# A change to a kernel

A Trainium2 kernel in raw Bass. Each change is traced through the code before it is run; then its result is given, and at the end why.

## The inputs

From the reference program:

~~~python
D_MODEL = 1024
BATCH = 1
SEQ = 512
DEPTH = 1
CONV_DIM = D_MODEL
CONV_KERNEL = 31
SSM_EXPAND = 2
SSM_DIM = SSM_EXPAND * D_MODEL
SSM_HEAD_DIM = 64
SSM_HEADS = SSM_DIM // SSM_HEAD_DIM
SSM_GROUPS = 4
SSM_STATE = 128
SSM_CONV = 4
SSM_CHUNK = 128
SSM_BC = 2 * SSM_GROUPS * SSM_STATE
FFN_DIM = 2816
FFN_CONV = 3
DN_ALPHA = (2 * DEPTH) ** 0.25
DN_BETA = (8 * DEPTH) ** -0.25
LN_EPS = 1e-5
RMS_EPS = 1e-5
IN_SIZES = (2 * CONV_DIM, SSM_DIM, SSM_DIM + SSM_BC, SSM_HEADS, D_MODEL, D_MODEL)
IN_DIM = sum(IN_SIZES)
DEPTH_2 = 2
N_META = 16
MIX_WIDTH = D_MODEL
ATTN_WIDTH = MIX_WIDTH // 2
CONV_WIDTH = MIX_WIDTH - ATTN_WIDTH
HEAD_DIM = 64
N_Q_HEADS = ATTN_WIDTH // HEAD_DIM
N_KV_HEADS = 2
GROUP = N_Q_HEADS // N_KV_HEADS
KV_WIDTH = N_KV_HEADS * HEAD_DIM
CONV_GROUPS = 8
CONV_K = 3
WINDOW = 128
BLOCK = 128
LEAD_PAD = BLOCK - N_META
ROPE_THETA = 500000.0
ROT_DIM = HEAD_DIM // 4
D_FF = 4 * D_MODEL
IN_WIDTH = ATTN_WIDTH + 2 * KV_WIDTH + 3 * CONV_WIDTH
def setup_inputs(seed=0):
    out = dict(first_inputs(seed))
    for name, value in second_inputs(seed + 1).items():
        if name != "x":
            out[name + "_2"] = value
    return out
def setup_inputs(seed=0):
    import zlib
    import numpy as np
    out = dict(_drawn_inputs(seed))
    spreads = {}
    factors = {'conv_dw_b': 4.177,
     'conv_ln_g': 3.74,
     'conv_ln_b': 7.72,
     'ssm_conv_b': 6.191,
     'ssm_d': 6.994,
     'ssm_norm_w': 3.715,
     'ffn_dw_b': 6.411,
     'sinks_2': 8.0}
    for name, (base, spread) in spreads.items():
        noise = np.random.default_rng([zlib.crc32(name.encode()), seed]).standard_normal(out[name].shape)
        drawn = base * np.exp(spread * noise) if base else spread * noise
        out[name] = __import__('jax').numpy.asarray(drawn.astype(out[name].dtype))
    for name, factor in factors.items():
        out[name] = (out[name] * factor).astype(out[name].dtype)
    return out
~~~

## The kernel

This version passes the check below. Parts that the changes do not touch are left out, as marked.

~~~python
import math
from contextlib import ExitStack
import numpy as np
import concourse.bass as bass
from concourse import mybir
F32 = mybir.dt.float32
F32R = mybir.dt.float32r
ALU = mybir.AluOpType
ACT = mybir.ActivationFunctionType
AX_X = mybir.AxisListType.X
P = 128
D = 1024
KD = D // P
T = 512
SSM = 2 * D
HEADS, HEAD_P = SSM // 64, 64
GROUPS, STATE, CHUNK = 4, 128, 128
CHUNKS = T // CHUNK
# ... lines 19 to 32 left out
X_PARTS = 4
DT_AT = 6
META = 16
L = T + META
# ... lines 37 to 45 left out
ROT, THETA = 16, 500000.0
NEG = -1.0e30
UNIT = 16 * P
# ... lines 49 to 70 left out
WORK, _ = make_plan(True)
# ... lines 72 to 79 left out
SOURCE = _source()
# ... lines 81 to 93 left out
NCOLS = _place_cols()
# ... lines 95 to 98 left out
def build(nc, xT, metaT, wstream, cols_d, heads_d, const1_d, const2_d, acs_d, outT):
    ctx = ExitStack()
    with ctx:
        sems = {}
        def sem(name):
            sems[name] = ctx.enter_context(nc.semaphore(name))
            return sems[name]
# ... lines 106 to 110 left out
        const1 = fixed("const1", N1)
        cols = fixed("cols", NCOLS + 8)
        scrap = iter(8 * [cols[:, NCOLS + j:NCOLS + j + 1] for j in range(8)])
        raw = [fixed(f"raw{s}", UNIT) for s in range(2)]
        whi = [fixed(f"whi{s}", UNIT, F32R) for s in range(2)]
        wlo = [fixed(f"wlo{s}", UNIT, F32R) for s in range(2)]
        ahi = fixed("ahi", KD * L, F32R)
        alo = fixed("alo", KD * L, F32R)
        mu, std, rstd = (nc.alloc_sbuf_tensor_at(name, [P, L], F32, offset=top[0] + 4 * L * j)
# ... lines 120 to 125 left out
        TB = 4 * T
        H0 = (R_END - R - 4 * KD * L) // 256 * 256
        x_in = at("x_in", 32 * TB, KD * T)
# ... lines 129 to 142 left out
        dtt = [at(f"dtt{s}", ssd0 + s * TB, T, parts=32) for s in range(8)]
        heads = at("heads", ssd0 + 31 * TB, 8, parts=32)
        yn_lo = at("yn_lo", 0, XT * T, F32R)
        yn_hi = at("yn_hi", 16 * TB, XT * T, F32R)
        VW = T + TAPS - 1
# ... lines 148 to 151 left out
        t0 = ssd0 + 16 * TB
        sumsq = [std, rstd, at("sumsq2", t0, T), at("sumsq3", t0 + TB, T)]
        rst = at("rst", t0, T)
        ring = [at(f"ring{s}", t0 + s * TB, T) for s in range(2)]
        ysq = [at(f"ysq{s}", t0 + (4 + s) * TB, T) for s in range(2)]
        ysq4 = [at(f"ysq4{s}", ssd0 + b * TB, T) for s, b in enumerate((4, 5, 6, 11))]
# ... lines 158 to 163 stand in the diff
        gb = at("gb", ssd0 + 8 * TB, KD * T)
        ga = at("ga", 8 * TB, KD * T)
        chi = at("chi", 16 * TB, KD * T, F32R)
        clo = at("clo", 0, KD * T, F32R)
        mixhi = at("mixhi", 24 * TB, KD * T, F32R)
        mixlo = at("mixlo", v0, KD * T, F32R)
# ... lines 170 to 211 left out
        PS = ctx.enter_context(nc.psum_tensor("PS", [P, 8 * 512], F32))
        def bank(b, n=512, off=0, parts=P):
            return PS[0:parts, b * 512 + off:b * 512 + off + n]
        def wide(b):
            return PS[:, b * 512:(b + 2) * 512].rearrange("p (a c) -> p a c", a=2)[:, :, 0:HALF]
        class Span:
# ... lines 218 to 222 left out
            def half(self, t, k, h, stride=L):
                c = k * stride + self.first * (stride == L) + h * self.n // 2
                return t[:, c:c + self.n // 2]
            def cols(self, t, h):
                return t[:, h * self.n // 2:(h + 1) * self.n // 2]
            def fit(self, ap):
                return split2(ap) if self.parts == 2 else ap
            def psum(self, b):
                return wide(b) if self.parts == 2 else bank(b)
            def tile(self, slot, m):
                return self.psum((slot * 2 + m) * self.parts)
        every = Span(True)
        def split_banks(stage, span, u):
            if span.parts == 2:
# ... lines 237 to 246 left out
        def keys(b):
            return (1,) if b == 0 else (0, 1)
        def split2(ap):
            return ap.rearrange("p (a c) -> p a c", a=2)
        def col(name, k):
            a = COLS[name][0]
# ... lines 253 to 263 stand in the diff
        unit_done, tile0_done = sem("unit_done"), sem("tile0_done")
        psum_free = [sem(f"psum_free{s}") for s in range(2)]
        out_done = sem("out_done")
        turn = {"pool": sem("turn_pool")}
        class Counter:
            def __init__(self, s, base=0):
                self.sem, self.base = s, base
        def norm_sems(name, what="pe act dve hi lo"):
            return {a: sem(f"{name}_{a}") for a in what.split()}
        def after(eng, counter, value):
            eng.wait_ge(counter.sem, value + counter.base)
        n_in, n_conv, n_1, n_2 = ({a: Counter(s) for a, s in norm_sems(name).items()}
# ... lines 276 to 288 left out
        xin_ok, vout_ok = sem("xin_ok"), sem("vout_ok")
# ... lines 290 to 319 left out
        def square_read(n, k):
            return (n is n_2) * (KD - 2) + max(k, 1)
        def centred(k, pe_odd):
            return k + 1 + (0 if pe_odd else max(k - 1, 0))
        def summed(pe_odd):
            return KD + (0 if pe_odd else KD)
# ... lines 326 to 335 left out
                eng.sem_inc(turn[who])
        def units(stage, body, first=0, end=None):
            for u in range(first, stage.n if end is None else end):
                body(u // 2, u % 2)
        @block.sync
        def _(sp):
# ... lines 342 to 352 stand in the diff
            with sp.Fori((WORK["gate_b"].u0 + 1) // 2, UNITS // 2) as i:
                for s in range(2):
                    sp.wait_ge(lo_ready, 2 * i + s - 1)
                    sp.dma_start(raw[s][:, :], wstream[bass.ds(2 * i + s, 1)].rearrange("a p n -> (a p) n")
                                 ).then_inc(raw_in[s], 16)
            for u in range(UNITS // 2 * 2, UNITS):
                sp.wait_ge(lo_ready, u - 1)
                sp.dma_start(raw[u % 2][:, :], wstream[u]).then_inc(raw_in[u % 2], 16)
            last = span_of(LAYERS - 1)
            for h in range(2):
                for k in range(KD):
                    after(sp, layers[-1]["n_mpost"]["dve"], h * KD + k + 1)
                    sp.dma_start(outT[:, k, h * T // 2:(h + 1) * T // 2], last.half(hres, k, h)).then_inc(out_done, 16)
            sp.wait_ge(out_done, 32 * KD)
        @block.gpsimd
        def _(pool):
            def low(u):
                pool.wait_ge(hi_ready, u + 1)
# ... lines 371 to 376 stand in the diff
                    hold(pool, zs_ok, 2 * g + (j // 2 + 1), "pool")
                    t = cut(xbc, g * (GP * T) + j * T, T)
                    nc.gpsimd.tensor_tensor(t, t, zs[j][:, :], ALU.mult).then_inc(yg_ok, 1)
                for j in range(GP):
                    gated(j)
            def add_squares(n, span):
                a = acc2[:, 0:span.n]
                for k in range(1, KD):
                    after(pool, n["sq"], k + 1)
                    nc.gpsimd.drain()
                    nc.gpsimd.tensor_tensor(a, sq3[0][:, 0:span.n] if k == 1 else a, sq3[k % 2][:, 0:span.n], ALU.add
# ... lines 388 to 392 left out
        def _(pe):
            def passes(out, w, blk, hi, lo, first, last):
                wh, wl = (t[:, blk * P:(blk + 1) * P] for t in w)
                n = len(out)
                for o, h in zip(out, hi):
                    nc.tensor.matmul(o, wh, h, start=first, stop=False)
                for o, h in zip(out, lo):
# ... lines 400 to 403 left out
            def claim(stage, i, s):
                hold(pe, lo_ready, stage.u0 + s + 1 + 2 * i, "pe")
                hold(pe, psum_free[stage.slot(s)], stage.used(i, s), "pe")
            def tile(stage, hi, lo, width, parts, s, m, ks, base=None, stride=None, first=0):
                slot = stage.slot(s)
                base = slot * 2 * parts if base is None else base
                out = [bank(base + m * parts + h, width) for h in range(parts)]
                for k in ks:
                    cs = [k * (stride or width * parts) + first + h * width for h in range(parts)]
                    mm = passes(out, w2[slot], m * stage.nk + k, [hi[:, c:c + width] for c in cs],
                                [lo[:, c:c + width] for c in cs], k == 0, k == stage.nk - 1)
                if ks[-1] == stage.nk - 1:
                    mm.then_inc(tile0_done if m < stage.nm - 1 else unit_done, 1)
# ... lines 417 to 467 left out
            def spin(turns, b=7):
                for _ in range(turns):
                    nc.tensor.matmul(bank(b, 128, 384), ident, ones, start=True, stop=True)
            def first_mean(n, ready, b):
                pe.wait_ge(ready, FIRST)
                nc.tensor.matmul(bank(b), ones, acc1[:, :], start=True, stop=True).then_inc(n["pe"].sem, 1)
            def shifted_sums(n, ready, src, sums):
# ... lines 475 to 477 left out
                chunk_sums(src[:, (KD - 1) * T:KD * T], False, True, 7).then_inc(n["pe"].sem, 1)
# ... lines 479 to 481 left out
                chunk_sums(sq1[(KD - 1) % 2], False, True, 6).then_inc(n["pe"].sem, 1)
# ... lines 483 to 488 left out
            def shifted_rows(n, ready, src, sums):
                spin(3, 5)
                shifted_sums(n, ready, src, sums)
                spread_row(n, REST, mu, 4)
                spin(4, 5)
                spread_row(n, RECIP, rstd, 5)
            def mean(n, ready):
                pe.wait_ge(ready, KD)
                nc.tensor.matmul(bank(4), ones, acc1[:, :], start=True, stop=True).then_inc(n["pe"].sem, 1)
            def chunk_sums(squares, first, last, b=6):
                for c in range(CHUNKS):
                    mm = nc.tensor.matmul(PS[32 * c:32 * c + 32, b * 512:b * 512 + P], ones[:, 0:32],
                                          squares[:, c * P:(c + 1) * P], start=first, stop=last)
                return mm
            def variance(n, pe_odd=True):
                if pe_odd:
                    spin(5)
                    for k in range(KD):
                        after(pe, n["act"], k + 1)
                        chunk_sums(sq1[k % 2], k == 0, k == KD - 1).then_inc(n["pe"].sem, 1)
                else:
                    after(pe, n["dve"], summed(False))
                    chunk_sums(acc1, True, True).then_inc(n["pe"].sem, 1)
# ... lines 512 to 519 stand in the diff
            def sum_squares(n, nk, b, span=every):
                after(pe, n["acc"], nk)
                w = span.width
                for h in range(span.parts):
                    mm = nc.tensor.matmul(bank(b + h, w), ones, acc2[:, h * w:(h + 1) * w], start=True, stop=True)
                mm.then_inc(n["pe"].sem, 1)
            def linear2(stage, hi, lo, span, *args, **more):
                linear(stage, hi, lo, span.width, span.parts, *args, **more)
            def sum_half(n, h, count, b, span):
                after(pe, n["acc"], count)
                nc.tensor.matmul(bank(b, span.n // 2), ones, span.cols(acc2, h), start=True, stop=True
                                 ).then_inc(n["pe"].sem, 1)
            def first_units(stage, w, n, span, amid):
                for h in range(2):
                    orders = [(k, (0, 1)) for k in range(KD)] if h == 0 and w[1] is not w2[stage.slot(1)] else [
                        (k, (u,)) for u in range(2) for k in range(KD)]
                    for step, (k, us) in enumerate(orders):
                        after(pe, n["lo"], h * KD + k + 1)
                        for u in us:
                            if h == 0 and k == 0:
                                pe.wait_ge(lo_ready, stage.u0 + u + 1)
                            for m in range(2):
                                half_tile(stage, w[u], u, m, h, [k], ahi, alo, span, L,
                                          (unit_done if m else tile0_done) if h and k == KD - 1 else None)
                        if h == 0 and step == amid[0]:
                            amid[1]()
            def unscaled_rest(n, stage, span, end=None):
                slot = stage.slot(1)
                def sums():
                    pe.wait_ge(psum_free[slot], stage.used(0, 1) + 1)
                    sum_squares(n, KD, (slot * 2 + 1) * span.parts, span)
                amid = {2: sums}
                if end is None:
                    amid[3] = lambda: after(pe, n["std"], 1)
                linear2(stage, ahi, alo, span, None, 0, None, amid, end, stride=L, first=span.first, begun=2)
            def unscaled(n, stage, span=every, end=None):
                slot = stage.slot(0)
                def sums():
                    pe.wait_ge(psum_free[slot], stage.used(0, 0) + 1)
                    sum_squares(n, KD, (slot * 2 + 1) * span.parts, span)
                linear2(stage, ahi, alo, span, normed(n), 4, {1: sums}, {2: lambda: after(pe, n["std"], 1)}, end,
                        stride=L, first=span.first)
# ... lines 562 to 580 stand in the diff
                for j, t in enumerate((dtt[6], dtt[5])):
                    for c in range(CHUNKS):
                        mm = nc.tensor.transpose(bank(4, 32, j * 128 + c * 32), t[0:32, c * P:(c + 1) * P],
                                                 const1[0:32, 0:32])
                mm.then_inc(dt_ps, 1)
            def chunk_ends():
                pe.wait_ge(dt_tok, 1)
                nc.tensor.matmul(bank(5, 128), last_row, tok[:, 0:128], start=True, stop=True).then_inc(end_ps, 1)
            linear(WORK["xbc"], ahi, alo, T, hooks={DT_AT - 1: dt_tokens, DT_AT + 1: chunk_ends})
            pe.wait_ge(ends_ok, 1)
            def gate_unit(m):
                if m == 0:
                    claim(WORK["gate_b"], 0, 0)
                tile(WORK["gate_b"], ahi, alo, T, 1, 0, m, range(KD), 4 + 2 * WORK["gate_b"].slot(0))
            stage = WORK["z_glu"]
            for g in range(GROUPS):
                def z_glu(u, m):
                    if m == 0:
                        claim(stage, 2 * g + u // 2, u % 2)
                    tile(stage, ahi, alo, T, 1, u % 2, m, range(KD), 4 + 2 * stage.slot(u % 2))
                def x_transposes(j):
                    hold(pe, x_ok, g * GP + (j + 1), "pe")
                    hold(pe, xdt_ok, g * GP + max(j - 1, 0), "pe")
                    for c in range(CHUNKS):
# ... lines 605 to 683 left out
            def group_scales():
                pe.wait_ge(ss_rec, 1)
                for g in range(GROUPS):
                    r = slice(32 * g, 32 * g + 1)
                    nc.tensor.matmul(bank(4 + g), ones[r, :], rst[r, :], start=True, stop=True).then_inc(ss_bc, 1)
# ... lines 689 to 707 left out
            for i in range(KD // 2):
                for t in range(2):
                    hold(pe, psum_free[0], (stage.u0 + 1) // 2 + 2 * i + (t - 1), "pe")
                    for s in range(2):
# ... lines 712 to 721 left out
                        mm.then_inc(unit_done, 1)
            shifted_rows(n_2, r2_ok, res2, sums_2)
            spin(11, 6)
            for l, y in enumerate(layers):
# ... lines 726 to 736 left out
                def part(u, m, ks=range(KD)):
                    if m == 0 and ks[0] == 0:
                        i, s = (u - 1) // 2, (u - 1) % 2
                        pe.wait_ge(lo_ready, stage.u0 + u + 1)
# ... lines 741 to 752 left out
                pe.wait_ge(const2_in, 16 * (l + 1))
# ... lines 754 to 843 left out
                for h in range(2):
                    for u in (2, 3):
# ... lines 846 to 848 left out
                        for m in range(2):
                            half_tile(stage, w2[slot], u, m, h, range(KD), ahi, alo, span, L,
                                      (unit_done if m else tile0_done) if h else layer_sems["half_done"])
# ... lines 852 to 857 left out
                for h in range(2):
                    if h:
                        linear2(WORK[f"up{h}_{l}"], ahi, alo, span, stride=L, first=span.first)
# ... lines 861 to 864 left out
                sums_at = stage.slot(0) * 4 + 2 if span.parts == 2 else 1
                for h in range(2):
                    for u in (KD - 2, KD - 1):
                        slot = stage.slot(u % 2)
                        if h == 0:
                            claim(stage, u // 2, u % 2)
                        for ks in (range(FFH // 2), range(FFH // 2, FFH)):
                            half_tile(stage, w2[slot], u, 0, h, ks, f2hi, f2lo, span, span.n,
                                      (unit_done if h else layer_sems["half_done"]) if ks[0] else None)
                            if h and u == KD - 2 and ks[0] == 0:
                                sum_half(y["n_mpost"], 0, KD, sums_at, span)
                if l + 1 == LAYERS:
                    sum_half(y["n_mpost"], 1, KD + 2, sums_at + 2, span)
        @block.scalar
        def _(act):
# ... lines 880 to 888 stand in the diff
                    return
                slot = stage.slot(s)
                hold(act, unit_done, stage.u0 + s + 1 + 2 * i, "act")
                hold(act, raw_in[slot], 16 * i + 16 * ((stage.u0 + s) // 2 + 2), "act")
                nc.scalar.activation(whi[slot][:, :], raw[slot][:, :], ACT.Copy).then_inc(hi_ready, 1)
            def evacuate(stage, body, first=0, end=None):
# ... lines 895 to 897 left out
                units(stage, unit, first, end)
            def ln_squares(n, src, beside=None, pe_odd=True):
                for k in range(KD):
                    if beside and k in beside:
                        beside[k]()
                    after(act, n["dve"], centred(k, pe_odd))
                    if pe_odd and k > 1:
                        after(act, n["pe"], k)
                    nc.scalar.activation(sq1[k % 2][:, :], src[:, k * T:(k + 1) * T], ACT.Square).then_inc(n["act"].sem, 1)
            def ln_std(n, pe_odd=True):
                after(act, n["pe"], 1 + KD if pe_odd else 2)
                nc.scalar.activation(std[:, 0:P], bank(6, P), ACT.Sqrt, bias=col("eps5", 0), scale=1.0 / D
                                     ).then_inc(n["act"].sem, 1)
            def carried(n, dst, tiles=range(FIRST, KD)):
                for k in tiles:
                    c = slice(k * T, (k + 1) * T)
                    nc.scalar.activation(dst[:, c], alo[:, c].bitcast(F32), ACT.Copy, scale=ALPHA).then_inc(n["hi"].sem, 1)
            def shifted_square(n, src, k):
# ... lines 916 to 918 left out
                nc.scalar.activation(sq1[k % 2][:, :], src[:, k * T:(k + 1) * T], ACT.Square).then_inc(n["act"].sem, 1)
# ... lines 920 to 923 left out
            def shifted_copies(n):
                after(act, n["pe"], 5)
                nc.scalar.activation(rstd[:, 0:T], bank(5), ACT.Copy).then_inc(n["act"].sem, 1)
                after(act, n["dve"], OFF)
                nc.scalar.activation(mu[:, 0:T], bank(4), ACT.Copy).then_inc(n["act"].sem, 1)
            def ln_out(n, src, g, b, func, dst, hi, tiles=range(KD), pe_odd=True, count=None):
                for k in tiles:
                    after(act, n["dve"], (summed(pe_odd) + 1 if count is None else count) + k + 1)
                    nc.scalar.activation(dst(k), src[:, k * T:(k + 1) * T], func, bias=col(b, k), scale=col(g, k))
                    if hi is not None:
                        drain()
                        nc.scalar.activation(hi[:, k * T:(k + 1) * T], dst(k), ACT.Copy).then_inc(n["hi"].sem, 1)
# ... lines 936 to 938 left out
            def split_spare(j, u):
                act.wait_ge(raw_in[u % 2], 16 * (u // 2 + 1))
                nc.scalar.activation(wx[j][0][:, :], raw[u % 2][:, :], ACT.Copy).then_inc(hi_ready, 1)
            def split_unit(u, done):
                act.wait_ge(unit_done, done)
                act.wait_ge(raw_in[u % 2], 16 * (u // 2 + 1))
                nc.scalar.activation(whi[u % 2][:, :], raw[u % 2][:, :], ACT.Copy).then_inc(hi_ready, 1)
            def square_half(n, q, h, src, span):
                after(act, n["acc"], q - 1)
                nc.scalar.activation(span.cols(sq3[q % 2], h), src, ACT.Square).then_inc(n["sq"].sem, 1)
            def root_half(n, nk, h, b, span):
                after(act, n["pe"], h + 1)
                nc.scalar.activation(span.cols(std, h), bank(b, span.n // 2), ACT.Sqrt, bias=col("eps6", 0),
                                     scale=1.0 / (nk * P)).then_inc(n["std"].sem, 1)
            def fold_half(post, n, g, k, h, span):
                after(act, post["dve"], h * KD + k + 1)
                nc.scalar.activation(span.half(ahi, k, h), span.half(hres, k, h), ACT.Copy, scale=col(g, k)
                                     ).then_inc(n["hi"].sem, 1)
            def square(n, k, src, span=every):
# ... lines 958 to 960 left out
                nc.scalar.activation(dst if src.shape == dst.shape else split2(dst), src, ACT.Square).then_inc(n["sq"].sem, 1)
            def root(n, nk, b, span=every):
                after(act, n["pe"], 1)
                nc.scalar.activation(span.fit(std[:, 0:span.n]), span.psum(b), ACT.Sqrt, bias=col("eps6", 0),
                                     scale=1.0 / (nk * P)).then_inc(n["std"].sem, 1)
            def fold(n, g, k, span=every):
# ... lines 967 to 976 stand in the diff
            nc.scalar.activation(dtt[0][:, :], bank(0, parts=32), ACT.Identity, bias=heads[:, 0:1]
                                 ).then_inc(psum_free[0], 1)
            stage = WORK["glu0"]
            split_next(stage, 0, 0)
            nc.scalar.activation(sig[0][:, 0:T], bank(2 * stage.slot(0) + 1), ACT.Sigmoid).then_inc(sig_ok, 1)
            def dt_exponential():
                drain()
                nc.scalar.activation(dtt[1][:, :], dtt[0][:, :], ACT.Abs)
                nc.scalar.activation(heads[:, 2:3], heads[:, 1:2], ACT.Exp)
# ... lines 986 to 1007 left out
            nc.scalar.activation(tok[:, :], bank(4, 256), ACT.Copy).then_inc(dt_tok, 1)
# ... lines 1009 to 1017 left out
            def x_copy(g, j):
                nc.scalar.activation(x_slot[j % 2][:, :], cut(xbc, g * (GP * T) + j * T, T), ACT.Copy).then_inc(x_ok, 1)
            def group_start(g):
                nc.scalar.activation(b_slot[:, :], cut(xbc, g * T + BT0 * T, T), ACT.Copy).then_inc(b_ok, 1)
# ... lines 1022 to 1032 left out
            for g in range(GROUPS):
# ... lines 1034 to 1073 left out
                def bt_copy():
                    hold(act, bt_ps, g + 1, "act")
                    hold(act, st_ps, g, "act")
                    nc.scalar.activation(bt_sb[:, 0:384], bank(2, 384), ACT.Copy).then_inc(bt_ok, 1)
# ... lines 1078 to 1106 left out
            for s in range(2):
                act.wait_ge(acs_in[s], 16 * (HEADS // 2 + 1))
# ... lines 1109 to 1136 left out
            def ssm_out_unit(i, s, slot):
                hold(act, ring_used, 2 * i, "act")
                nc.scalar.activation(ring[s][:, :], bank(2 * slot), ACT.Copy).then_inc(psum_free[slot], 1)
# ... lines 1140 to 1154 left out
            def mix_unit(i, s, slot):
                for m in range(2):
                    hold(act, mix_ok, 4 * i + (2 * s + m + 1), "act")
                    c = 2048 * i + (2 * s + m) * T
                    nc.scalar.activation(cut(mixhi, c, T), cut(gb, c, T), ACT.Copy).then_inc(mixhi_ok, 1)
# ... lines 1160 to 1172 left out
            def up_unit(i, s, slot):
# ... lines 1174 to 1181 left out
                nc.scalar.activation(cut(fhi, 2 * T * i + s * T, T), fg[s][1][:, :], ACT.Copy).then_inc(fhi_ok, 1)
# ... lines 1183 to 1185 left out
            act.dma_start(hres[:, :].rearrange("p (k t) -> p k t", k=KD)[:, :, 0:META], metaT).then_inc(meta_in, 16)
# ... lines 1187 to 1197 left out
            act.wait_ge(meta_in, 16)
# ... lines 1199 to 1201 left out
            for l, y in enumerate(layers):
                after(act, y["pad_ok"], 1)
                act.dma_start(const2[:, :], const2_d).then_inc(const2_in, 16)
# ... lines 1205 to 1207 left out
                for u in range(3):
# ... lines 1209 to 1212 left out
                    act.wait_ge(unit_done, stage.u0 + u + 1)
# ... lines 1214 to 1287 left out
                for k in range(4):
                    nc.scalar.activation(span.of(ahi, k), span.of(ya, k), ACT.Copy
                                         ).then_inc(y["n_attn"]["hi"].sem, 1)
                for k in range(4):
                    after(act, y["n_conv"]["dve"], k + 1)
                    nc.scalar.activation(ahi[:, (4 + k) * L:(5 + k) * L], nv[k % 2][:, :], ACT.Copy
                                         ).then_inc(y["n_conv"]["hi"].sem, 1)
# ... lines 1295 to 1301 left out
                def out_half(u, h, m):
# ... lines 1303 to 1306 left out
                    else:
                        act.wait_ge(unit_done, stage.u0 + u + 1)
                    src = bank(split_banks(stage, span, u) + 2 * m + h, span.n // 2)
# ... lines 1310 to 1339 left out
                W = span.n
                for h in range(2):
# ... lines 1342 to 1354 left out
                    def first_relus(s):
                        act.wait_ge(unit_done, stage.u0 + s + 1)
                        for m in range(2):
                            rows = rl[2 * s + m][:, 0:W]
# ... lines 1359 to 1401 left out
                sums_1 = sums_at + (1 if span.parts == 2 else 2)
# ... lines 1403 to 1414 left out
                root_half(y["n_mpost"], KD, 1, sums_1, span)
# ... lines 1416 to 1420 left out
        def _(dve):
            drain = nc.vector.drain
            v = nc.vector
            def low(s, n, after_pool=None):
                hold(dve, hi_ready, n + 1, "dve")
                if after_pool is not None:
                    dve.wait_ge(lo_ready, after_pool)
                v.tensor_tensor(wlo[s][:, :], raw[s][:, :], whi[s][:, :].bitcast(F32), ALU.subtract
                                ).then_inc(lo_ready, 1)
            def low_at(u, after_pool=False):
                low(u % 2, u, u if after_pool else None)
            def low_next(stage, i, s):
# ... lines 1433 to 1439 stand in the diff
                        t = src[:, k * T:(k + 1) * T]
                        v.scalar_tensor_tensor(t, bank(4), -1.0 / D, t, ALU.mult, ALU.add).then_inc(n["dve"].sem, 1)
                    if k == 1 and not pe_odd:
                        after(dve, n["act"], 1)
                        v.tensor_copy(acc1[:, :], sq1[0][:, :]).then_inc(n["dve"].sem, 1)
                    elif k > 1 and not pe_odd:
                        after(dve, n["act"], k)
                        drain()
                        v.tensor_tensor(acc1[:, :], acc1[:, :], sq1[(k - 1) % 2][:, :], ALU.add).then_inc(n["dve"].sem, 1)
                for u in units:
# ... lines 1450 to 1460 stand in the diff
                    after(dve, n["hi"], k + 1)
                    c = slice(k * T, (k + 1) * T)
# ... lines 1463 to 1469 stand in the diff
                        act_low(k - 2)
                if hi is not None:
                    act_low(KD - 2)
                    act_low(KD - 1)
            def shift(n, src, k, b):
                t = src[:, k * T:(k + 1) * T]
                return v.scalar_tensor_tensor(t, bank(b), -1.0 / (FIRST * P), t, ALU.mult, ALU.add)
            def carry(n, src, ks):
                for k in ks:
                    after(dve, n["hi"], k - FIRST + 1)
                    t, c = src[:, k * T:(k + 1) * T], slice(k * T, (k + 1) * T)
                    v.scalar_tensor_tensor(t, ahi[:, c].bitcast(F32), ALPHA, t, ALU.mult, ALU.add)
            def shifts(n, src, b):
                after(dve, n["pe"], 1)
                drain()
                for k in (FIRST, FIRST + 1, *range(FIRST), *range(FIRST + 2, KD)):
                    o = shift(n, src, k, b)
# ... lines 1487 to 1489 left out
            def square_sum(n, k, sums):
                after(dve, n["act"], k + 1)
                drain()
                v.tensor_tensor(sums[:, :], sq1[0][:, :] if k == 1 else sums[:, :], sq1[k % 2][:, :], ALU.add
                                ).then_inc(square_sums, 1)
            def shifted_sum(src, k, done):
                a = src[:, FIRST * T:(FIRST + 1) * T] if k == FIRST + 1 else acc1[:, :]
                drain()
                v.tensor_tensor(acc1[:, :], a, src[:, k * T:(k + 1) * T], ALU.add).then_inc(done, 1)
            def shifted_norm(n, src, lo, each, rows, copied):
                t = src[:, (KD - 1) * T:KD * T]
                drain()
                v.tensor_tensor(sq1[(KD - 1) % 2][:, :], t, t, ALU.mult).then_inc(n["dve"].sem, 1)
# ... lines 1503 to 1511 left out
                v.reciprocal(rstd[:, 0:P], std[:, 0:P]).then_inc(n["dve"].sem, 1)
# ... lines 1513 to 1522 left out
                def act_low(k):
                    after(dve, n["hi"], FIRST + k + 1)
                    c = slice(k * T, (k + 1) * T)
                    v.tensor_tensor(lo[:, c], src[:, c], ahi[:, c].bitcast(F32), ALU.subtract).then_inc(n["lo"].sem, 1)
                for k in range(KD):
                    t = src[:, k * T:(k + 1) * T]
                    drain()
                    v.tensor_tensor(t, t, rows[0], ALU.mult).then_inc(n["dve"].sem, 1)
# ... lines 1531 to 1540 left out
            def add_up(tile, done):
                drain()
                v.tensor_tensor(acc1[:, :], acc1[:, :], tile, ALU.add).then_inc(done, 1)
            def lows(n, k, src, first, span=every):
                after(dve, n["hi"], k + 1)
                v.tensor_tensor(span.of(alo, first + k), src, span.of(ahi, first + k).bitcast(F32), ALU.subtract
                                ).then_inc(n["lo"].sem, 1)
            def add_square(n, k, span=every):
# ... lines 1549 to 1553 left out
                else:
                    v.tensor_tensor(a, a, q, ALU.add).then_inc(n["acc"].sem, 1)
            def low_spare(j, u):
                dve.wait_ge(hi_ready, u + 1)
                v.tensor_tensor(wx[j][1][:, :], raw[u % 2][:, :], wx[j][0][:, :].bitcast(F32), ALU.subtract
                                ).then_inc(lo_ready, 1)
            def add_square_half(n, q, h, span):
# ... lines 1561 to 1563 left out
                v.tensor_tensor(a, a, span.cols(sq3[q % 2], h), ALU.add).then_inc(n["acc"].sem, 1)
            def residual_half(n, g, span, h, hn, hg, beside):
# ... lines 1566 to 1568 left out
                def low_half(k):
                    if hn is not None:
                        after(dve, hn["hi"], h * KD + k + 1)
                        v.scalar_tensor_tensor(span.half(alo, k, h), span.half(hres, k, h), col(hg, k),
                                               span.half(ahi, k, h).bitcast(F32), ALU.mult, ALU.subtract
                                               ).then_inc(hn["lo"].sem, 1)
                for k in range(KD):
# ... lines 1576 to 1578 left out
                    v.tensor_tensor(r, r, t, ALU.add).then_inc(n["dve"].sem, 1)
# ... lines 1580 to 1584 left out
            def fold(n, g, k, span):
                after(dve, n["hi"], k + 1)
                v.scalar_tensor_tensor(span.of(alo, k), span.of(hres, k), col(g, k), span.of(ahi, k).bitcast(F32),
                                       ALU.mult, ALU.subtract).then_inc(n["lo"].sem, 1)
            def row_scale(n, span=every):
                after(dve, n["std"], 1)
                v.reciprocal(rstd[:, 0:span.n], std[:, 0:span.n])
                drain()
            def residual(n, g, span, each):
                row_scale(n, span)
                for k in range(KD):
                    t, h = span.of(zres, k), span.of(hres, k)
                    v.scalar_tensor_tensor(t, t, col(g, k), rstd[:, 0:span.n], ALU.mult, ALU.mult)
                    drain()
                    v.tensor_tensor(h, h, t, ALU.add).then_inc(n["dve"].sem, 1)
                    each(k)
            def folding(n, g, span=every):
                def each(k):
                    if k:
                        fold(n, g, k - 1, span)
                    if k == KD - 1:
                        fold(n, g, k, span)
# ... lines 1607 to 1617 stand in the diff
                    drain()
                    for u in tiles:
                        src, acc = cut(vpad, u * VW + w, T), cut(vout, u * T, T)
                        wc = col("conv_w", u * TAPS + w)
                        if isinstance(w, int) and w == 0:
                            v.tensor_scalar(acc, src, wc, col("conv_b", u), ALU.mult, ALU.add)
                        else:
                            v.scalar_tensor_tensor(acc, src, wc, acc, ALU.mult, ALU.add)
            stage = WORK["glu0"]
# ... lines 1627 to 1665 left out
            def dt_sums():
# ... lines 1667 to 1670 left out
                v.scalar_tensor_tensor(dt_[:, :], q_[:, :], 2.0, x_[:, :], ALU.mult, ALU.add).then_inc(dt_ready, 1)
# ... lines 1672 to 1694 left out
            for g in range(0, GROUPS):
                def y_out(j):
# ... lines 1697 to 1703 left out
                    v.tensor_tensor(t, t, e, ALU.add).then_inc(y_ok, 1)
# ... lines 1705 to 1728 left out
                v.tensor_tensor(cbm[:, :].rearrange("p (c t) -> p c t", c=CHUNKS),
                                bank(3).rearrange("p (c t) -> p c t", c=CHUNKS),
                                causal.unsqueeze(1).to_broadcast([P, CHUNKS, P]), ALU.mult).then_inc(cbm_ok, 1)
# ... lines 1732 to 1790 left out
            for s in range(2):
                dve.wait_ge(acs_in[s], 16 * (HEADS // 2 + 1))
# ... lines 1793 to 1799 left out
            def y_low(k):
# ... lines 1801 to 1804 left out
                v.tensor_tensor(yn_lo[:, c], xbc[:, c], yn_hi[:, c].bitcast(F32), ALU.subtract).then_inc(ylo_ok, 1)
# ... lines 1806 to 1840 left out
            def mix_unit(i, s):
                slot = stage_c.slot(s)
                g = stage_c.u0 + s + 1
                for m in range(2):
# ... lines 1845 to 1853 left out
                    v.tensor_tensor(cut(gb, c, T), cut(gb, c, T), cut(ga, c, T), ALU.add).then_inc(mix_ok, 1)
# ... lines 1855 to 1862 left out
            def w_o_tile(k):
# ... lines 1864 to 1866 left out
                else:
                    dve.wait_ge(unit_done, stage_w.u0 + u + 1)
# ... lines 1869 to 1929 left out
            def down_tile(k):
# ... lines 1931 to 1936 left out
                dve.wait_ge(unit_done, 2 * k + stage_d.u0 + 2)
# ... lines 1938 to 1940 left out
                else:
                    v.tensor_tensor(res2[:, c], res2[:, c], bank(4 + 2 * t), ALU.add).then_inc(n_2["dve"].sem, 1)
# ... lines 1943 to 1959 left out
            for l, y in enumerate(layers):
# ... lines 1961 to 1978 left out
                dve.wait_ge(const2_in, 16 * (l + 1))
# ... lines 1980 to 1982 left out
                def rope(j):
# ... lines 1984 to 1990 left out
                    v.tensor_tensor(dst, rot[:, 0:L], rot[:, L:2 * L], ALU.add).then_inc(y["rope_ok"].sem, 1)
# ... lines 1992 to 1995 left out
                def gated(j):
                    dve.wait_ge(unit_done, stage.u0 + 4 + j)
# ... lines 1998 to 2009 left out
                def b_gate(j):
# ... lines 2011 to 2013 left out
                    else:
                        dve.wait_ge(unit_done, stage.u0 + u + 1)
# ... lines 2016 to 2022 left out
                v.tensor_tensor(vt, vt, rstd[:, :], ALU.mult).then_inc(y["vch_ok"].sem, 1)
# ... lines 2024 to 2054 left out
                def output(n):
# ... lines 2056 to 2064 left out
                    v.tensor_tensor(o3, bank(far + 2, 256).rearrange("p (j n) -> p j n", j=4),
                                    den.unsqueeze(2).to_broadcast([P, 4, 64]), ALU.mult).then_inc(y["o_ok"].sem, 1)
# ... lines 2067 to 2143 left out
                W = span.n
                for h in range(2):
                    stage = WORK[f"up{h}_{l}"]
                    rl_ok, f_ok, f2hi_ok, f2lo_ok = (y[f"{a}{h}"] for a in ("rl_ok", "f_ok", "f2hi_ok", "f2lo_ok"))
                    def up_body(i, s):
# ... lines 2149 to 2156 left out
                        for m in range(2):
                            c = 4 * W * i + (2 * s + m) * W
                            hold(dve, f2hi_ok, 4 * i + (2 * s + m + 1), "dve")
                            v.tensor_tensor(cut(f2lo, c, W), rl[2 * s + m][:, 0:W], cut(f2hi, c, W).bitcast(F32),
                                            ALU.subtract).then_inc(f2lo_ok.sem, 1)
# ... lines 2162 to 2168 left out
                for u in range(KD - 2):
                    slot = stage.slot(u % 2)
                    dve.wait_ge(unit_done, stage.u0 + u + 1)
                    t = span.fit(span.of(zres, u))
                    v.tensor_tensor(t, t, span.tile(slot, 0), ALU.add).then_inc(psum_free[slot], 1)
# ... lines 2174 to 2178 left out
                def zadd(u, h):
                    if h:
                        dve.wait_ge(unit_done, stage.u0 + u + 1)
# ... lines 2182 to 2226 left out
    def pairs(stage, b, order=None):
# ... lines 2228 to 2287 left out
def _constants():
# ... lines 2289 to 2296 left out
    half = ROT // 2
# ... lines 2298 to 2337 left out
~~~

## The check

Each version is built for the chip and then run in the instruction-level simulator with its race detector on. The run must end, and the outputs must be finite and agree with the reference within bounds. A version can fail by a data race, a semaphore race, a deadlock, NaN or inf, wrong values, a read of memory that it has not written, or a refusal by the build. The simulator fills memory that was never written with NaN and refuses most reads of bytes that still belong to an earlier tile. The race detector takes semaphore waits and drains, with what follows from them, as order. Queue order serves between TensorE's matmuls and transposes, except in the row-tile case below; on another engine it does not order a compute instruction's write after an earlier compute instruction's read, whatever the distance. It also counts as data races, when nothing orders them, two engines on one PSUM bank and 32-partition quadrant, reads included; two matmuls from different row tiles of one tiling mode into one bank and quadrant; and two Pool instructions in which different Q7 cores both read or both write the same 16 partitions, the cores being counted from each operand's start partition. A wait on an engine's compute instruction covers its earlier compute instructions. Most reads of SBUF or PSUM bytes last written under another tensor's name are refused, padding included.

## Change 1, to the kernel above

~~~diff
--- before.py
+++ after.py
@@ -158,6 +158,7 @@
         sq1 = ysq
         acc1 = at("acc1", t0 + 6 * TB, T)
         sums_1, sums_2 = at("sums_1", t0, T), at("sums_2", t0 + 7 * TB, T)
+        x_sum = [*ysq, acc1, sums_1]
         sig = [mu, std]
         cbm = at("cbm", vo0 + 8 * TB, T)
         m_slot += [at(f"m_slot{s}", vo0 + (2 * s - 2) * TB, T) for s in (2, 3)]
@@ -253,11 +254,16 @@
             if isinstance(k, int):
                 return cols[:, a + k:a + k + 1]
             return cols[:, bass.ds(k + a, 1)]
+        def dt_block(t):
+            return t[:, 0:KD * P].rearrange("p (k n) -> p k n", k=KD)[:, :, 0:HEADS]
+        def chunked(t):
+            return t.rearrange("p (c n) -> p c n", c=CHUNKS)
         def cut(t, start, n):
             return t[:, start:start + n] if isinstance(start, int) else t[:, bass.ds(start, n)]
         ident, ones = const1[:, 0:128], const1[:, 128:256]
         causal, last_row = const1[:, 256:384], const1[:, 384:512]
-        params_in, meta_in, const2_in = sem("params_in"), sem("meta_in"), sem("const2_in")
+        const_in, params_in, meta_in, const2_in = sem("const_in"), sem("params_in"), sem("meta_in"), sem("const2_in")
+        glu_hi, glu_lo = sem("glu0_half_hi"), sem("glu0_half_lo")
         x_in_s = [sem(f"x_loaded{j}") for j in range(X_PARTS)]
         raw_in = [sem(f"raw_in{s}") for s in range(2)]
         hi_ready, lo_ready = sem("whi_ready"), sem("wlo_ready")
@@ -342,11 +348,8 @@
             for j in range(X_PARTS):
                 c = slice(j * KD // X_PARTS * T, (j + 1) * KD // X_PARTS * T)
                 sp.dma_start(x_in[:, c], xT[:, c]).then_inc(x_in_s[j], 16)
-            sp.dma_start(const1[:, :], const1_d).then_inc(params_in, 16)
-            sp.dma_start(cols[:, 0:NCOLS], cols_d).then_inc(params_in, 16)
-            sp.dma_start(heads[:, 0:2], heads_d).then_inc(params_in, 16)
-            for s in range(2):
-                sp.dma_start(raw[s][:, :], wstream[SOURCE[s]]).then_inc(raw_in[s], 16)
+            sp.dma_start(raw[1][:, :], wstream[SOURCE[1]]).then_inc(raw_in[1], 16)
+            sp.dma_start(raw[0][:, 0:KD * P], wstream[SOURCE[0]][:, 0:KD * P]).then_inc(raw_in[0], 16)
             for u in range(2, WORK["gate_b"].u0 + 1):
                 sp.wait_ge(lo_ready, u - 1)
                 sp.dma_start(raw[u % 2][:, :], wstream[SOURCE[u]]).then_inc(raw_in[u % 2], 16)
@@ -371,6 +374,19 @@
                 pool.wait_ge(lo_ready, u)
                 nc.gpsimd.tensor_tensor(wlo[u % 2][:, :], raw[u % 2][:, :], whi[u % 2][:, :].bitcast(F32),
                                         ALU.subtract).then_inc(lo_ready, 1)
+            half = slice(0, KD * P)
+            pool.wait_ge(raw_in[1], 16)
+            nc.gpsimd.tensor_copy(whi[1][:, half], raw[1][:, half]).then_inc(glu_hi, 1)
+            nc.gpsimd.drain()
+            nc.gpsimd.tensor_tensor(wlo[1][:, half], raw[1][:, half], whi[1][:, half].bitcast(F32), ALU.subtract
+                                    ).then_inc(glu_lo, 1)
+            pool.wait_ge(hi_ready, 1)
+            nc.gpsimd.tensor_tensor(dt_block(wlo[0]), dt_block(raw[0]), dt_block(whi[0]).bitcast(F32), ALU.subtract
+                                    ).then_inc(lo_ready, 1)
+            half = slice(KD * P, UNIT)
+            pool.wait_ge(hi_ready, 2)
+            nc.gpsimd.tensor_tensor(wlo[1][:, half], raw[1][:, half], whi[1][:, half].bitcast(F32), ALU.subtract
+                                    ).then_inc(lo_ready, 1)
             with pool.Fori(0, GROUPS) as g:
                 def gated(j):
                     hold(pool, y_ok, g * GP + (j + 1), "pool")
@@ -512,8 +528,8 @@
             def spread(n, pe_odd=True):
                 after(pe, n["dve"], summed(pe_odd) + 1)
                 for c in range(CHUNKS):
-                    row = ident[:, 32 * c:32 * c + 1].to_broadcast([P, P])
-                    mm = nc.tensor.matmul(bank(5, P, c * P), row, rstd[:, 0:P], start=True, stop=True)
+                    r = slice(32 * c, 32 * c + 1)
+                    mm = nc.tensor.matmul(bank(4 + c, P), ones[r, :], rstd[r, 0:P], start=True, stop=True)
                 mm.then_inc(n["pe"].sem, 1)
             def normed(n):
                 return lambda k: after(pe, n["lo"], k + 1)
@@ -562,19 +578,33 @@
             def free_banks(stage):
                 for k in range(2):
                     pe.wait_ge(psum_free[stage.slot(k)], stage.used(0, k))
-            pe.wait_ge(params_in, 48)
-            mean(n_in, xin_ok)
-            variance(n_in)
-            spin(8)
+            pe.wait_ge(const_in, 16)
+            for j in range(X_PARTS):
+                pe.wait_ge(xin_ok, j + 1)
+                mm = nc.tensor.matmul(bank(4), ones, x_sum[j][:, :], start=j == 0, stop=j == X_PARTS - 1)
+            mm.then_inc(n_in["pe"].sem, 1)
+            for k in range(KD):
+                after(pe, n_in["act"], k + 1)
+                chunk_sums(sq1[k % 2], k == 0, k == KD - 1).then_inc(n_in["pe"].sem, 1)
+                if k < KD - 2:
+                    spin(1)
+            spin(4, 5)
             spread(n_in)
-            spin(16)
-            pair = WORK["dt"], WORK["glu0"]
-            for stage in pair:
-                claim(stage, 0, 0)
+            spin(7, 3)
+            def dt_tile(k):
+                a, b, w = ahi[:, k * T:(k + 1) * T], alo[:, k * T:(k + 1) * T], slice(k * P, k * P + HEADS)
+                nc.tensor.matmul(bank(0, parts=HEADS), whi[0][:, w], a, start=k == 0, stop=False)
+                nc.tensor.matmul(bank(0, parts=HEADS), whi[0][:, w], b, start=False, stop=False)
+                return nc.tensor.matmul(bank(0, parts=HEADS), wlo[0][:, w], a, start=False, stop=k == KD - 1)
+            pe.wait_ge(glu_lo, 1)
+            pe.wait_ge(lo_ready, 1)
             for k in range(KD):
                 after(pe, n_in["lo"], k + 1)
-                for stage in pair:
-                    tile(stage, ahi, alo, T, 1, 0, 0, [k])
+                mm = dt_tile(k)
+                if k == KD - 1:
+                    mm.then_inc(unit_done, 1)
+                tile(WORK["glu0"], ahi, alo, T, 1, 0, 0, [k])
+            pe.wait_ge(lo_ready, 2)
             tile(WORK["glu0"], ahi, alo, T, 1, 0, 1, range(KD))
             def dt_tokens():
                 pe.wait_ge(dt_ready, 2)
@@ -880,9 +910,6 @@
             drain = nc.scalar.drain
             def table(func):
                 nc.scalar.activation(next(scrap), ident[:, 0:1], func)
-            def split_first(u):
-                act.wait_ge(raw_in[u % 2], 16 * (u // 2 + 1))
-                nc.scalar.activation(whi[u % 2][:, :], raw[u % 2][:, :], ACT.Copy).then_inc(hi_ready, 1)
             def split_next(stage, i, s):
                 if isinstance(i, int) and stage.u0 + 2 * i + s + 2 >= UNITS:
                     hold(act, unit_done, stage.u0 + s + 2 * i + 1, "act")
@@ -967,10 +994,18 @@
                 t = span.of(hres, k)
                 nc.scalar.activation(span.of(ahi, k), t, ACT.Copy, scale=col(g, k)).then_inc(n["hi"].sem, 1)
                 square(n, k, t, span)
-            act.wait_ge(params_in, 48)
+            act.dma_start(const1[:, :], const1_d).then_inc(const_in, 16)
+            act.wait_ge(const_in, 16)
+            act.dma_start(cols[:, 0:NCOLS], cols_d).then_inc(params_in, 16)
+            act.dma_start(heads[:, 0:2], heads_d).then_inc(params_in, 16)
             table(ACT.Sqrt)
-            ln_squares(n_in, x_in, {2: lambda: split_first(0), 4: lambda: split_first(1)})
+            ln_squares(n_in, x_in)
+            act.wait_ge(params_in, 32)
             ln_std(n_in)
+            act.wait_ge(raw_in[0], 16)
+            nc.scalar.activation(dt_block(whi[0]), dt_block(raw[0]), ACT.Copy).then_inc(hi_ready, 1)
+            act.wait_ge(raw_in[1], 16)
+            nc.scalar.activation(whi[1][:, KD * P:UNIT], raw[1][:, KD * P:UNIT], ACT.Copy).then_inc(hi_ready, 1)
             ln_out(n_in, x_in, "ln_in_g", "ln_in_b", ACT.Identity, lambda k: x_in[:, k * T:(k + 1) * T], ahi)
             stage = WORK["dt"]
             split_next(stage, 0, 0)
@@ -1433,7 +1468,7 @@
                 low(stage.slot(s), 2 * i + (stage.u0 + s + 2))
             def tap(acc, ps, w, sh, n=T):
                 return v.scalar_tensor_tensor(acc[:, sh:n], ps[:, 0:n - sh], w, acc[:, sh:n], ALU.mult, ALU.add)
-            def layer_norm(n, src, hi, lo, each=None, pe_odd=True, units=(), late=None, rows=None):
+            def layer_norm(n, src, hi, lo, each=None, pe_odd=True, units=(), late=None):
                 after(dve, n["pe"], 1)
                 for k in range(KD + 1):
                     if k < KD:
@@ -1450,11 +1485,8 @@
                     low_at(u)
                 after(dve, n["act"], KD + 1)
                 v.reciprocal(rstd[:, 0:P], std[:, 0:P]).then_inc(n["dve"].sem, 1)
-                if rows is None:
-                    after(dve, n["pe"], KD + 2 if pe_odd else 3)
-                    rows = bank(5)
-                else:
-                    after(dve, n["act"], KD + 2)
+                after(dve, n["pe"], KD + 2 if pe_odd else 3)
+                rows = chunked(PS[:, 4 * 512:8 * 512])[:, :, 0:P]
                 def act_low(k):
                     if late and k == late[0]:
                         low_at(late[1])
@@ -1463,7 +1495,7 @@
                     v.tensor_tensor(lo[:, c], src[:, c], hi[:, c].bitcast(F32), ALU.subtract).then_inc(n["lo"].sem, 1)
                 for k in range(KD):
                     t = src[:, k * T:(k + 1) * T]
-                    v.tensor_tensor(t, t, rows, ALU.mult).then_inc(n["dve"].sem, 1)
+                    v.tensor_tensor(chunked(t), chunked(t), rows, ALU.mult).then_inc(n["dve"].sem, 1)
                     if each is not None:
                         each(k)
                     if hi is not None and k >= 2:
@@ -1607,11 +1639,11 @@
                 return each
             v3 = vpad[:, :].rearrange("p (k t) -> p k t", k=KD)
             v.memset(v3[:, :, 0:TAPS - 1], 0.0)
-            v.memset(acc1[:, :], 0.0)
-            for k in range(KD):
-                dve.wait_ge(x_in_s[k * X_PARTS // KD], 16)
-                add_up(x_in[:, k * T:(k + 1) * T], xin_ok)
-            layer_norm(n_in, x_in, ahi, alo, units=(0, 1))
+            for j in range(X_PARTS):
+                dve.wait_ge(x_in_s[j], 16)
+                v.tensor_tensor(x_sum[j][:, :], x_in[:, 2 * j * T:(2 * j + 1) * T], x_in[:, (2 * j + 1) * T:(2 * j + 2) * T],
+                                ALU.add).then_inc(xin_ok, 1)
+            layer_norm(n_in, x_in, ahi, alo)
             low_at(2)
             def long_taps(tiles, a, b, start=None):
                 for w in range(a, b) if start is None else [start + k for k in range(a, b)]:
~~~

### Trace

1. Hunks in order.
 - `x_sum` lists `ysq[0]`, `ysq[1]`, `acc1`, `sums_1`.
 - `dt_block` is a 3-D view of 8 blocks × 32 columns. `chunked` is a 4-chunk view.
 - New semaphores are `const_in`, `glu_hi` and `glu_lo`.
 - SP loads `raw[1]` whole, then `raw[0][:, 0:1024]`. The const loads leave SP.
 - Pool gains a copy into half of `whi[1]`, the low half of `wlo[1]`, the dt low part (`lo_ready`), and the other half of `wlo[1]` (`lo_ready`).
 - `spread` uses one-row operands and banks 4 to 7, columns 0:128.
 - The PE prologue has four accumulated mean matmuls, variance with spins, `dt_tile`, then glu0 tiles.
 - ACT issues the const DMAs and splits dt and half of glu0 after `ln_std`.
 - DVE forms pair sums and reads rows from four banks. It no longer does `low_at(0)` and `low_at(1)`, but keeps `low_at(2)`.

2. Mean. DVE waits `x_in_s[j]` ≥ 16 and adds tiles 2j and 2j+1, which covers all 8 tiles for j = 0..3. `xin_ok` reaches 4, and PE waits for j+1 each time. The bank 4 group starts at j = 0 and stops at j = 3. Does ACT overwrite `ysq[0]` (= `sq1[0]`) before PE has read it? ACT waits `n_in.dve` ≥ 1, which DVE raises only after `after(dve, n["pe"], 1)`, and that increment sits on the last mean matmul. The reuse is ordered. The exact address of `t0` relative to `x_in` depends on left-out lines.

3. Counts of `n_in.pe`: mean 1, variance 2..9, spread 10. ACT waits 9 and DVE waits 10. Counts of `n_in.dve`: shifts 8, reciprocal 9, and `spread` waits 9. All agree.

4. Banks 4 to 7. `spread` overwrites bank 4 (DVE shift reads) and bank 6 (ACT `ln_std` read). The wait for dve ≥ 9 covers the shifts, and the reciprocal itself followed `n_in.act` ≥ 9, so both readers are done. The four row tiles go to four different banks. `spin(4, 5)` runs before the spread, in full-array mode and at columns 384:512, so it is not another row tile of the same mode. `spin(7, 3)` touches bank 3 while DVE reads 4 to 7, so there is no shared bank. glu0 m = 1 later starts bank 3 afresh on the same queue.

5. Spread values. Partition 32c of `rstd` holds chunk c, because `chunk_sums` writes partitions 32c..32c+31. With K = 1, `ones[r, :]` times `rstd[r, 0:P]` copies that row to 128 partitions. Starts 0/32/64/96 are the legal row positions in the Trainium skill's TensorE page. `chunked(t)` pairs chunk c with bank 4+c, so shapes are [128, 4, 128] on both sides. Values hold. Another caller of `spread` (n_conv) would now occupy four banks; its neighbouring instructions are left out, and so is any caller passing `rows=`.

6. Constants. PE waits `const_in` before using `ones`. ACT waits it before `table`. `cols` and `heads` are waited with `params_in` ≥ 32 before `ln_std`, and DVE's later use of `col` follows `n_in.act` ≥ 9. The scrap columns lie past `NCOLS`, outside the DMA.

7. Weights. dt reads columns k*128..k*128+31 of `whi[0]` and `wlo[0]`, exactly the `dt_block` bytes, all inside the loaded 1024 columns. glu0 m = 0 uses blocks 0..7, the half Pool splits (`glu_lo` ≥ 1). m = 1 uses blocks 8..15, guarded by `pe.wait_ge(lo_ready, 2)`. The Pool copy is followed by `drain` before its read back. Whether a Pool copy into F32R rounds as the ACT copy does is not something the Trainium skill says.

8. Who increments `lo_ready`? Pool's first is after `hi_ready` ≥ 1, and its second, on `wlo[1][:, 1024:2048]`, is after `hi_ready` ≥ 2. DVE's `low_at(2)` becomes `low(0, 2, None)`: it waits `hi_ready` ≥ 3, with no wait on `lo_ready`, then increments `lo_ready`. Formerly units 0, 1 and 2 were all DVE's, in queue order. Now the third increment comes from another engine. Is DVE's ordered after Pool's second?

9. Following `hi_ready` = 3 back. ACT raises it in `split_next(stage, 0, 0)` for dt: `unit_done` ≥ 1 and `raw_in[0]` ≥ 32.
 - `unit_done` 1 sits on PE's `dt_tile(7)`, which waited `glu_lo` ≥ 1, `lo_ready` ≥ 1 and `n_in.lo` ≥ 8. PE's wait for `lo_ready` ≥ 2 comes after that matmul.
 - `raw_in[0]` = 32 needs SP's u = 2 load, which waits `lo_ready` ≥ 1.
 - ACT's own earlier waits are on DVE, PE and DMAs. DVE's waits before `low_at(2)` are on PE and ACT.
 
 None passes through Pool's second increment. `hi_ready` 2 only lets Pool start it; nothing waits for its completion.

10. Consequence. With Pool slow, `lo_ready` can go 1 (Pool dt), 2 (DVE unit 2), 3 (Pool glu0 half). PE's `pe.wait_ge(lo_ready, 2)` before glu0 m = 1 would then pass on DVE's increment while `wlo[1]`'s second half is unwritten. SP's u = 3 wait, `lo_ready` ≥ 2, would likewise let a DMA overwrite `raw[1]` while Pool reads it. In simulated time Pool probably finishes well before ACT's eight `ln_out` steps, so values would likely be right, but that is timing and not order. Elsewhere this hand-over carries a wait: Pool's `low` has `pool.wait_ge(lo_ready, u)`, and DVE's `low` has `after_pool`. `low_at(2)` uses neither.

11. The remaining reuse of `whi[0]` and `wlo[0]` for unit 2 is ordered by `unit_done` ≥ 1 and `hi_ready` ≥ 3. Banks 4 to 7 are released by PE's `n_in.lo` ≥ 8 before later stages.

12. Weighing. The arithmetic, banks and counts of the new prologue hold on the printed lines. The unordered Pool and DVE increments of `lo_ready` let one wait be met by different increments. The possible data races on `wlo[1]` and `raw[1]` derive from it and need an unlikely schedule. A semaphore race report is the forecast. The hidden n_conv use of `spread` is a lesser risk.

Verdict before the run: it fails with a semaphore race (chance of passing: 22 in 100).

### Result

The version failed with a semaphore race.

~~~text
SemaphoreRace: DVE (I-16142) increments semaphore 113:wlo_ready from 2 to 3 and is not ordered after SP (I-177)'s wait for it >= 2, which can be met by Pool (I-299) (incremented it to 2) and also by this update: on hardware the wait may pass after either.
~~~

## Trying a fix

Steps 8 to 10 found it: DVE's `low_at(2)` (I-16142) can raise `lo_ready` before Pool's second increment (I-299), so SP's wait for at least 2 (I-177) may count either. DVE must first wait for 2, which `after_pool=True` supplies.

~~~diff
--- before.py
+++ after.py
@@ -1645,5 +1645,5 @@
                                 ALU.add).then_inc(xin_ok, 1)
             layer_norm(n_in, x_in, ahi, alo)
-            low_at(2)
+            low_at(2, True)
             def long_taps(tiles, a, b, start=None):
                 for w in range(a, b) if start is None else [start + k for k in range(a, b)]:
~~~

`low_at(2, True)` adds a DVE wait for `lo_ready` of at least 2. Only Pool's two increments can then meet it, so DVE's third follows them, and SP's and PE's waits for 2 count fixed updates. Pool's second needs only `hi_ready` 2, which ACT raises before `ln_out`, so no waiting cycle arises. No count changes. The main risk is a second fault hidden at the left-out use of `spread` by n_conv; a pass is likelier. Chance of passing: 82 in 100.

The patched version failed with a data race.

~~~text
PsumBankConflict: PSUM bank conflict (core 0): PE WRITE(PS) and the earlier DVE READ(PS) both use PSUM bank 7, partitions 0-31, and nothing orders them: the earlier instruction is DVE instruction #652 and engine PE is only synchronized with DVE instructions through #649. Two engines may not access one 2048-byte PSUM bank within the same 32-partition quadrant at the same time, reads included and whether or not their bytes overlap (here partitions 0-127 on DVE and 0-127 on PE): the bank is one single-ported RAM per partition and the hardware does not arbitrate. On trn2 the NEFF runs to completion and NRT reports TRAINIUM_NC_ERROR_TYPE_PSUM_COLLISION (NRT_EXEC_COMPLETED_WITH_ERR, code 1004), a colliding read can return corrupted data and a colliding Activation or DVE write is mostly dropped; measured for every pairing of a PE write, an Activation read or write and a DVE read or write in one block, clean across quadrants and across banks. Order the two with a semaphore wait, or put them on different banks. (neuron-cc's scheduler fences such pairs, in a pass concourse does not run; Tile s
~~~

### A second try, on top of the first

The first try cured the semaphore race; a bank conflict that it hid now shows. PE writes PSUM bank 7 after DVE #652 read it, while PE is ordered only through DVE #649. The change made every `layer_norm` read `rows` from banks 4 to 7; before, all read `bank(5)`. For `n_in`, `spin(7, 3)` and the wait for `n_in["lo"]` of 8 keep PE off those reads. #652 lies well past that short prologue, so it is likely a row multiply of `n_conv`, and the PE write likely a left-out `spin` with its default `b=7` behind `spread`, whose wait reaches only the reciprocal. The shared lines set this off. `n_conv` needs its reads confined to bank 5 again. Choosing by `n` in both `spread` and `layer_norm` gives that; moving the default of `spin` would touch unseen banks.

~~~diff
--- before.py
+++ after.py
@@ -530,5 +530,9 @@
                 for c in range(CHUNKS):
                     r = slice(32 * c, 32 * c + 1)
-                    mm = nc.tensor.matmul(bank(4 + c, P), ones[r, :], rstd[r, 0:P], start=True, stop=True)
+                    if n is n_in:
+                        mm = nc.tensor.matmul(bank(4 + c, P), ones[r, :], rstd[r, 0:P], start=True, stop=True)
+                    else:
+                        mm = nc.tensor.matmul(bank(5, P, c * P), ident[:, r].to_broadcast([P, P]), rstd[:, 0:P],
+                                              start=True, stop=True)
                 mm.then_inc(n["pe"].sem, 1)
             def normed(n):
@@ -1487,5 +1491,5 @@
                 v.reciprocal(rstd[:, 0:P], std[:, 0:P]).then_inc(n["dve"].sem, 1)
                 after(dve, n["pe"], KD + 2 if pe_odd else 3)
-                rows = chunked(PS[:, 4 * 512:8 * 512])[:, :, 0:P]
+                rows = chunked(PS[:, 4 * 512:8 * 512])[:, :, 0:P] if n is n_in else chunked(bank(5))
                 def act_low(k):
                     if late and k == late[0]:
~~~

`n_conv` gets back the bank, operands and columns of the passing kernel, so a PE write to bank 7 no longer meets its row reads. `n_in` keeps the one-row operands and four banks. Both matmul forms and both row views give 4 chunks of 128 columns, and no count moves. The risk is that the conflicting write belongs elsewhere in left-out code, or that a third fault is hidden; the return to the earlier layout makes a pass likely. Chance of passing: 84 in 100.

The patched version passed the check.

The last run confirms both repairs in the simulator; the patched version was not run on a chip. The patch cures both faults. It gives up the four-bank, one-row `spread` for `n_conv`, and DVE's unit 2 now waits for Pool's second half. Placing #652 in `n_conv` and blaming a `spin` were guesses at left-out lines; the pass fits the first and does not test the second. The two edits of the second try were not tested apart.

## Why change 1 failed

The rule for the semaphore: an increment that a wait did not count is safe when ordered after the wait, or after the increments that the wait counted. In the starting kernel `units=(0, 1)` and `low_at(2)` all ran on DVE, one after another, which gave the second kind of order.

The second fault falls under the bank rule of the check: two engines on one PSUM bank and quadrant need an order, reads included. A wait that reaches only the reciprocal does not cover the row multiplies behind it. Before the change, `rows = bank(5)` kept those reads off bank 7, where `spin` writes by default.

A chip could be harmed. The Trainium skill's architecture overview says that engines run in parallel and synchronize only through semaphores. If Pool were late enough, SP's DMA could overwrite `raw[1]` during Pool's read, and PE could read the unwritten half of `wlo[1]`. The Trainium skill's PSUM page says that a bank collision raises an error and can corrupt the data read.

The trace in hindsight. Steps 8 to 10 decided the first result. Step 9's list of DVE's waits before `low_at(2)` is short: DVE also waits for the `x_in_s` DMA loads, which do not pass through Pool either.

Step 4 followed banks 4 to 7 for `n_in` only. Step 5 left the other caller of `spread` open because its lines are left out, and step 12 called it a lesser risk. Once the semaphore race was cured, a conflict on bank 7 showed, and giving other callers bank 5 again ended it. The shared `rows` line deserved as much doubt as `spread` itself.

The patched version keeps Pool's F32R copy and passes, so the rounding doubt of step 7 did not make the check fail. The timing estimate in step 10 was a guess.

To carry over. When some increments of a counting semaphore move to another engine, take each wait on that semaphore. Where every increment is 1, as for `lo_ready`, every increment that it does not count must be ordered after that wait, or after the increments that it counted. Where the moved increments come first, a wait for the last moved value before the first increment left on the old engine gives the second kind of order. When a shared helper comes to use more PSUM banks, check each caller for reads and writes of the added banks by other engines that nothing orders against the helper's.
